# A change to a kernel

A Trainium2 kernel in raw Bass. Each change is traced through the code before it is run; then its result is given, and at the end why.

## The inputs

From the reference program:

~~~python
D_MODEL = 1024
BATCH = 1
SEQ = 256
DEPTH = 2
HEAD_DIM = 64
MIX_WIDTH = D_MODEL
A_HEADS = 4
DIFF_QK_DIM = HEAD_DIM // 2
DIFF_V_DIM = HEAD_DIM
B_HEADS = 6
C_HEADS = 6
DILATED_PATTERNS = ((128, 1), (512, 4), (2048, 16))
Q_BLOCK = 128
ROPE_THETA = 10000.0
D_FF = 2816
CONV_WIDTH = 3
NORM_EPS = 1e-6
SUBLN_EPS = 1e-5
FORGET_BIAS_INIT = 4.0
A_Q = A_HEADS * 2 * DIFF_QK_DIM
A_K = A_HEADS * 2 * DIFF_QK_DIM
A_V = A_HEADS * DIFF_V_DIM
B_W = B_HEADS * HEAD_DIM
C_W = C_HEADS * HEAD_DIM
IN_COLS = A_Q + A_K + A_V + 3 * B_W + 3 * C_W + C_HEADS
GRID_W = 64
EPS = 1e-6
NA_HEADS = 6
NA_WIN_H = 8
NA_WIN_W = 16
A_WIDTH = NA_HEADS * HEAD_DIM
MLA_HEADS = 6
MLA_Q_RANK = 256
MLA_KV_RANK = 128
MLA_NOPE = 64
MLA_ROPE = 32
MLA_QK = MLA_NOPE + MLA_ROPE
MLA_V = 64
B_WIDTH = MLA_HEADS * MLA_V
CONV_GROUPS = 4
CONV_CH = CONV_GROUPS * HEAD_DIM
CONV_W = 3
C_WIDTH = CONV_CH
D_MIX = A_WIDTH + B_WIDTH + C_WIDTH
IN_COLS_2 = sum(IN_SIZES)
N_EXPERTS = 16
EXPERT_FF = 1024
def setup_inputs(seed=0):
    out = dict(first_inputs(seed))
    for name, value in second_inputs(seed + 1).items():
        if name != "x":
            out[name + "_2"] = value
    return out
def setup_inputs(seed=0):
    import zlib
    import numpy as np
    out = dict(_drawn_inputs(seed))
    spreads = {}
    factors = {'g_attn': 3.952,
     'diff_lambda': 3.565,
     'subln_g': 5.825,
     'g_mlp': 3.276,
     'conv_b': 4.23,
     'q_norm_a_2': 3.117,
     'k_norm_a_2': 3.32,
     'cq_norm_2': 3.652,
     'q_norm_b_2': 3.806,
     'k_norm_b_2': 3.653,
     'b_router_2': 8.0}
    for name, (base, spread) in spreads.items():
        noise = np.random.default_rng([zlib.crc32(name.encode()), seed]).standard_normal(out[name].shape)
        drawn = base * np.exp(spread * noise) if base else spread * noise
        out[name] = jnp.asarray(drawn.astype(out[name].dtype))
    for name, factor in factors.items():
        out[name] = (out[name] * factor).astype(out[name].dtype)
    return out
~~~

## The kernel

This version passes the check below. Parts that the changes do not touch are left out, as marked.

~~~python
import math
import numpy as np
import concourse.bass as bass
from concourse import mybir
from contextlib import ExitStack
F32 = mybir.dt.float32
ALU = mybir.AluOpType
ACT = mybir.ActivationFunctionType
AX = mybir.AxisListType
P = 128
T = 256
NC_ = T // P
D = 1024
KD = D // P
DEPTH = 2
N = 512
HD = 64
AH, BH, CH = 4, 6, 6
# ... lines 19 to 25 left out
EXP, CAP, EFF = 16, 32, 1024
EG = 4
GRID = 64
# ... lines 29 to 35 left out
SLOTS = 6
# ... lines 37 to 69 left out
def _b1_tiles():
    tiles = MODS_FIRST[:]
    for l in range(DEPTH):
# ... lines 73 to 79 left out
        for n, t in enumerate(steps):
            tiles.append(t)
            if LAGS[l] <= n < len(late) + LAGS[l]:
                tiles.append((late[n - LAGS[l]][0], "mod", late[n - LAGS[l]][1]))
# ... lines 84 to 88 left out
B1_SHIFT = -B1_N % SLOTS
# ... lines 90 to 95 left out
G_TILES = 3 * KD
GROUPS = EXP // EG
B2_N = B2_HEAD + GROUPS * G_TILES
PAIR = 2
G_SLOTS = SLOTS + PAIR
G_PAIRS = G_SLOTS // PAIR
UNITS = KD // PAIR
GROUP_UNITS = G_TILES // PAIR
assert G_TILES % G_SLOTS == 0 and SLOTS == 6 and B2_HEAD == SLOTS + PAIR and KD % PAIR == 0
# ... lines 105 to 120 stand in the diff
      "kn": (28, 1)}
NC2 = 29
NCOLS = 2 * NC1 + 8 + 2 * NC2 + 8
R1 = {"fb": (0, 6), "lam": (6, 128)}
NR1 = 134
# ... lines 126 to 131 stand in the diff
FIRST_C = PAIRS1.index(("C", 0))
QK_BLOCK = {"A": (0, 2), "B": (4, 7), "C": (10, 13)}
# ... lines 134 to 147 left out
B2_COUNT = {
# ... lines 149 to 161 left out
    "b2_router_done": 2, "b2_router_read": 2,
    "b2_logits_done": 2, "b2_logits_ready": 2, "b2_affinity_exps": 2, "b2_affinity_ready": 2,
# ... lines 164 to 170 stand in the diff
}
NORMS1 = 2 * DEPTH
# ... lines 173 to 183 left out
ONCE = ("cols_loaded", "x_loaded", "first_tab_loaded", "b1_head_loaded0", "b1_head_loaded1", "b1_head_loaded2", "rows_loaded", "gate_bias", "csil", "rpb_loaded",
        "rpb_copied", "router_loaded", "pads_cleared", "fin_gain", "fin_sumsq", "fin_mean", "fin_rstd", "fin_scaled", "out_stored")
MISCOUNT = []
class Count:
    def __init__(self, sems, turn, counts, step, block=0):
        self.sems, self.turn, self.counts, self.step, self.block = sems, turn, counts, step, block
        self.sent, self.last = {}, None
    def at(self, name, k):
        if self.turn is None:
            return self.sems[name], k
        per = self.counts[name]
        if name in SHARED_COUNT:
            return self.sems[name], sum(per[:self.turn + self.block]) + k
        return self.sems[name], (sum(per[:self.turn]) if isinstance(per, tuple) else self.turn * per) + k
    def up(self, name=None):
        name = name or self.step
        self.sent[name] = self.sent.get(name, 0) + 1
        self.last = (name, self.sent[name])
        return self.sems[name]
    def own(self):
        return self.at(*self.last)
    def end(self):
        for name, n in self.sent.items():
            per = self.counts[name]
            at_ = self.turn + self.block if name in SHARED_COUNT else self.turn
            if n != (per[at_] if isinstance(per, tuple) else per):
                MISCOUNT.append((name, self.turn, n, per))
def two_blocks(nc, a, out):
    ctx = ExitStack()
    with ctx:
        def sb(name, shape):
# ... lines 215 to 227 stand in the diff
        gbuf = extra[:, 7168:10240]
        spare = sb("spare", [P, 2816])
# ... lines 230 to 232 left out
        sc = sb("sc", [P, 768])
        ps = [ctx.enter_context(nc.psum_tensor(f"ps{i}", [P, N], F32)) for i in range(8)]
        small = {}
        at = [0]
# ... lines 237 to 240 left out
        csil = sm_("csil", 8)
# ... lines 242 to 261 left out
        gmix = sm_("gmix", 8)
# ... lines 263 to 282 left out
        kgain = sm_("kgain", 2)
        sgain = sm_("sgain", 1)
# ... lines 285 to 291 stand in the diff
        tri = tb("tri")
        causal, mult = tb("causal"), tb("mult")
# ... lines 294 to 314 left out
        xk = wide[:, 0:2048].rearrange("p (c k q) -> p c k q", c=2, k=KD)
# ... lines 316 to 318 left out
        xsT = wide[:, 2048:3072].rearrange("p (k s) -> p k s", k=KD)
# ... lines 320 to 331 left out
        sems = {}
# ... lines 333 to 335 left out
        arrived = [ctx.enter_context(nc.semaphore(f"slot_loaded{i}")) for i in range(SLOTS + 2)]
        def b1_slot(t):
            return (t + B1_SHIFT) % SLOTS
        def b2_slot(t):
            return t % SLOTS
        def pair_slot(n):
            return SLOTS + 1 if n == G_PAIRS else (2, 4, SLOTS, 0)[(n if n < G_PAIRS else n - 1) % G_PAIRS]
        def pair_before(n):
            return n - G_PAIRS - 1 if n <= 2 * G_PAIRS else n - G_PAIRS
        seen = [0] * (SLOTS + 2)
        B1_ARR, B2_ARR, G_ARR = [], [], []
        for t, tile in enumerate(B1_TILES):
            seen[b1_slot(t)] += 32 if tile[1] == "up" else 16
            B1_ARR.append(seen[b1_slot(t)])
        for l in range(DEPTH):
            for t, (kind, j) in enumerate(B2_TILES):
                seen[b2_slot(t)] += 48 if kind == "small" else 16 * len(IN2_TILES[j][1]) if kind == "in" else 16
# ... lines 353 to 359 stand in the diff
        def b2_loaded(L, t):
            return arrived[b2_slot(t)], B2_ARR[L * B2_HEAD + t]
        def g_loaded(L, g, j):
            if isinstance(g, int):
                n = (g * G_TILES + j) // PAIR
                return arrived[pair_slot(n)], G_ARR[L][n]
            n = (G_TILES + j) // PAIR
            per = 16 * G_TILES // G_SLOTS
            return arrived[pair_slot(n)], g * per + (G_ARR[L][n] - per)
        def b1_used(t):
            return SLOTS + t + 1
        def b2_used(L, t):
            return L * B2_N + (B1_N + SLOTS + t + 1)
        def g_used(L, g, j):
            return g * G_TILES + (L * B2_N + B1_N + B2_HEAD + SLOTS + j + 1)
# ... lines 375 to 378 left out
        def pair_at(n):
            i = pair_slot(n)
            return extra[:, 0:PAIR * TILE] if i == SLOTS else ring[:, i:i + PAIR, :].rearrange("p s m -> p (s m)")
        def unit_long(n):
            q = n % GROUP_UNITS
            if q // UNITS == 2:
                return q % UNITS < UNITS // 2
            return n >= GROUP_UNITS or q >= UNITS + UNITS // 2
        def unit_part(n):
            r = n % UNITS
            if unit_long(n):
                e, k = EG // 2 * (r % 2), 2 * PAIR * (r // 2)
                return range(e, e + EG // 2), range(k, k + 2 * PAIR)
            return range(EG), range(PAIR * r, PAIR * (r + 1))
        def expert_at(n, e, k, o):
            es, ks = unit_part(n)
# ... lines 395 to 410 stand in the diff
        def down_weights(l, j):
            v = slot_at(B1_AT[(l, "down", j)]).rearrange("p (g e n m) -> p e n g m", g=2, e=2, n=2)
# ... lines 413 to 456 left out
                return tile_done, b1_used(B1_AT[(1, "up", j)])
# ... lines 458 to 493 left out
        def x_ready(L, c, n):
            if L == 0:
                return sems["b1_mlp_added"], 4 * (DEPTH - 1) + 2 * c + n + 1
# ... lines 497 to 499 left out
        def _(sp):
            bias = a["b_mod"].rearrange("l (s d) -> l s d", s=6)
            sp.dma_start(cols[:, :], a["cols"]).then_inc(sems["cols_loaded"], 16)
            def mod_tile(t):
                L, _, j = B1_TILES[t]
                src = a["w_mod"][L, :, j * N:(j + 1) * N].rearrange("(k p) n -> p k n", p=P)
                sp.dma_start(slot_at(t).rearrange("p (k n) -> p k n", k=KD), src).then_inc(arrived[b1_slot(t)], 16)
            def half_in(i, ks, sem):
                t = FAST + i
                src = a["w_in"][0, :, IN1_ORDER[i] * N:(IN1_ORDER[i] + 1) * N].rearrange("(k p) n -> p k n", p=P)
                sp.dma_start(slot_at(t).rearrange("p (k n) -> p k n", k=KD)[:, ks, :], src[:, ks, :]).then_inc(sem, 16)
            mod_tile(0)
            sp.dma_start(tab[:, 0:FIRST_TAB], a["tab"][:, 0:FIRST_TAB]).then_inc(sems["first_tab_loaded"], 16)
# ... lines 513 to 517 left out
            half_in(2, slice(0, 4), sems["b1_head_loaded2"])
            mod_tile(2)
# ... lines 520 to 526 stand in the diff
            sp.dma_start(rows[:, :], a["rows"].to_broadcast([P, NROWS])).then_inc(sems["rows_loaded"], 16)
            sp.dma_start(gates.rearrange("p (i n) m -> p i (n m)", i=2),
                         bias[0:1, 2::3, :].to_broadcast([P, 2, D])).then_inc(sems["gate_bias"], 16)
            for t, (L, kind, j) in enumerate(B1_TILES):
                if t < FAST + HALVED:
                    continue
                if (L, kind, j) == (0, "up", 4):
                    sp.wait_ge(sems["rpb_loaded"], 16)
                    sp.dma_start(copies.rearrange("l h c m -> (l h) c m"),
                                 rpad[0:84, :].unsqueeze(1).to_broadcast([84, GRID, P])).then_inc(sems["rpb_copied"], 16)
                    sp.dma_start(router[:, 0:DEPTH * KD * EXP].rearrange("p (l k n) -> p l k n", n=EXP, k=KD),
# ... lines 538 to 548 left out
                sem = arrived[b1_slot(t)]
# ... lines 550 to 559 left out
                elif kind == "up":
                    for half in range(2):
                        o = half * DFF + j * 256
                        src = a["w_up"][L, :, o:o + 256].rearrange("(k p) n -> p k n", p=P)
                        sp.dma_start(d8[:, :, half * 256:half * 256 + 256], src).then_inc(sem, 16)
# ... lines 565 to 570 left out
            for L in range(DEPTH):
                s = Count(sems, L, COUNTS, None, DEPTH)
                def head_tile(t):
# ... lines 574 to 576 left out
                    else:
                        sp.wait_ge(tile_done, g_used(L - 1, 0, GROUPS * G_TILES - 1 - PAIR * (3 - t // 2)))
                    dst = slot2(t)
                    sem = arrived[b2_slot(t)]
# ... lines 581 to 587 left out
                    elif kind == "out":
                        src = a["w_out_2"][L, :, j * N:(j + 1) * N].rearrange("(k p) n -> p k n", p=P)
# ... lines 590 to 597 left out
                def pair_rows(n):
                    g, q = n // GROUP_UNITS, n % GROUP_UNITS
                    w = (a["w_gate_2"], a["w_up_2"], a["w_down_2"])[q // UNITS]
                    es, ks = unit_part(n)
                    first = L * EXP + g * EG + es[0]
                    return w[first:first + len(es)].rearrange("e (p k) n -> p e k n", k=KD)[:, :, ks[0]:ks[0] + len(ks), :]
# ... lines 604 to 612 stand in the diff
                for t in range(SLOTS):
                    head_tile(t)
                sp.wait_ge(sems["b1_mlp_added"], 4 * DEPTH)
# ... lines 616 to 618 left out
                for c in range(2):
                    for r in range(2):
                        for key_row in range(4):
                            src = rel[:, 3 - (2 * c + r) + key_row, 63:63 + 127 * GRID]\
                                .rearrange("h (c m) -> c h m", m=127)[:, :, 0:GRID]
                            dst = nbias[r * 64:(r + 1) * 64, :, c, key_row * GRID:(key_row + 1) * GRID]
# ... lines 625 to 630 stand in the diff
                sp.wait_ge(*s.at("b2_taps_ready", 1))
                pair(1)
# ... lines 633 to 641 left out
                once_part(2)
                sp.wait_ge(*s.at("b2_slots_flipped", 1))
# ... lines 644 to 650 stand in the diff
            for c in range(2):
                sp.wait_ge(*x_ready(DEPTH, c, 1))
# ... lines 653 to 655 left out
        def _(pe):
            mm = nc.tensor.matmul
            pe.sem_inc(tile_done, SLOTS)
            def by_chunk(k, c):
                return xn[:, c, k * P:(k + 1) * P]
            def score(s, pre, mp, m, keys):
                if m >= 2:
                    pe.wait_ge(*s.at("att_max_ready", m - 1))
                for c in range(2):
                    o, n = keys[c]
                    last = mm(ps[4 + m % 2][:, o:o + n], mp["q"][:, c * P:(c + 1) * P], mp["k"][:, 0:n],
# ... lines 667 to 686 left out
            mix = [Count(sems, l, COUNTS, None, DEPTH) for l in range(DEPTH)]
# ... lines 688 to 704 left out
            for L in range(DEPTH):
# ... lines 706 to 762 left out
                if L == 0:
                    pe.wait_ge(sems["csil"], 1)
# ... lines 765 to 787 left out
                def qk_flip(u):
                    if u >= 2:
                        pe.wait_ge(*s.at("b1_qk_ready", u - 1))
                    for i in range(4):
                        b, c = 2 * u + i // 2, i % 2
                        kind, o = ("A", b) if b < 4 else ("B", b - 4) if b < 10 else ("C", b - 10)
                        col = B1_Q[kind] + o * P
                        last = nc.tensor.transpose(ps[6 + u % 2][:, i * P:(i + 1) * P],
# ... lines 796 to 802 stand in the diff
                        last = mm(ps[5][o:o + 32, 0:T], fgate[:, w:w + 32], h8[:, k, :], start=k < 4, stop=k >= 4)
                    last.then_inc(s.up("b1_gate_done"), 1)
                def gate_fold():
                    pe.wait_ge(*s.at("b1_gate_read", 1))
                    for c in range(2):
                        last = mm(ps[5][:, T + CH * c:T + CH * (c + 1)], fsum[:, c * P:(c + 1) * P], tb("fold")[:, 0:CH],
                                  start=True, stop=True)
                    last.then_inc(s.up("b1_gate_folded"), 1)
                def score1(p):
                    if p >= 2:
                        pe.wait_ge(*s.at("att_max_ready", 2 * p - 2))
                    if PAIRS1[p][0] == "C":
                        for e in range(2):
                            hd = 2 * PAIRS1[p][1] + e
                            pick = ident[32 * e:32 * e + CH, 32 * e + hd:32 * e + hd + 1].to_broadcast([CH, P])
                            mm(ps[(4, 0)[p % 2] + e][:, 0:P + T], pick, crow[32 * e:32 * e + CH, :], start=True, stop=False)
                    for c, (o, n) in enumerate(CAUSAL_KEYS):
                        for e in range(2):
                            h = half1(p, e)
                            v = slice(h["at"], h["at"] + h["n"])
                            last = mm(ps[(4, 0)[p % 2] + e][:, o:o + n], qkT[v, h["q"], c * P:(c + 1) * P], qkT[v, h["k"], 0:n],
# ... lines 824 to 1013 left out
                def up(j, o, n):
                    wt = slot_at(B1_AT[(L, "up", j)]).rearrange("p (k n) -> p k n", k=KD)
                    for half in (1, 0):
                        for f in range(2):
                            for k in range(KD):
                                w = half * 256 + f * P
                                last = mm(ps[2 * (j % 2) + half][:, f * T + o:f * T + o + n], wt[:, k, w:w + P],
                                          h8[:, k, o:o + n], start=k == 0, stop=k == KD - 1)
                    if o + n == T:
                        last.then_inc(tile_done, 1)
# ... lines 1024 to 1110 left out
            for L in range(DEPTH):
# ... lines 1112 to 1304 left out
                for i in range(4):
                    mm(ps[7][:, :], ident, tab[:, 0:N], start=True, stop=True)
                pe.wait_ge(*s.at("b2_slots_ready", 1))
                mm(ps[5][:, 0:1], ones, ones[:, 0:1], start=True, stop=True)
                for c in range(2):
                    last = nc.tensor.transpose(ps[5][:, c * EXP:(c + 1) * EXP], rcum[0:EXP, c * P:(c + 1) * P],
                                               ident[0:EXP, 0:EXP])
# ... lines 1312 to 1314 left out
                def group(g):
                    s = Count(sems, L * GROUPS + g, COUNTS, "g_dve_step")
# ... lines 1317 to 1331 stand in the diff
                                for n in range(2):
                                    for e in es:
                                        last = mm(ps[bank + n][e * CAP:(e + 1) * CAP, :],
                                                  lhs[:, k, e * CAP:(e + 1) * CAP], expert_at(n0, e, k, n * N),
                                                  start=k == 0, stop=k == KD - 1)
                                if n0 == 0:
                                    last.then_inc(tile_done, 1)
# ... lines 1339 to 1347 stand in the diff
                    for c in range(2):
                        last = nc.tensor.transpose(ps[6][:, c * P:(c + 1) * P],
                                                   selG[:, c, :, :].rearrange("p e s -> p (e s)"), ident)
                    last.then_inc(s.up("g_weights_flipped"), 1)
                    experts(0, xsT, 0, range(1, UNITS))
                    experts(1, xsT, 2)
                    pe.wait_ge(*s.at("g_hidden_ready", 2))
                    for hf in range(2):
                        for q in range(4):
                            k = 4 * hf + q
                            last = nc.tensor.transpose(ps[4 + hf][:, q * P:(q + 1) * P],
                                                       hid.rearrange("p (q k) -> p k q", k=KD)[:, k, :], ident)
# ... lines 1360 to 1366 left out
                    for i in range(4):
                        c, n = i // 2, i % 2
                        mm(ps[4 - 2 * c + n][:, :], pgT[:, c, :], ysb[:, n * N:(n + 1) * N], start=True, stop=True)\
# ... lines 1370 to 1375 left out
        def _(act):
            av = nc.scalar.activation
            act.wait_ge(sems["pads_cleared"], 4)
# ... lines 1379 to 1385 stand in the diff
                    v = sm[:, m % 3, keys[c][0]:keys[c][0] + keys[c][1]]
                    i = av(v, v, ACT.Exp, bias=nmx[:, 2 * m + c:2 * m + c + 1],
# ... lines 1388 to 1395 left out
            def square(n, c, h):
                v = slice(h * N, (h + 1) * N)
# ... lines 1398 to 1405 left out
            for L in range(DEPTH):
# ... lines 1407 to 1463 left out
                def product_copies(r):
                    act.wait_ge(*in_done(s, 1, r))
                    for n in range(2):
                        o = (2 * r + n) * N
                        av(proj1[:, 0, o:o + N], ps[in_bank(1, r)][:, :], ACT.Copy).then_inc(s.up("b1_proj_by_act"), 1)
# ... lines 1469 to 1540 left out
                for j in range(UPT):
# ... lines 1542 to 1546 left out
                    av(pT[:, j % 2, :], sm[:, j % 2, :], ACT.Silu).then_inc(s.up("b1_up_by_act"), 1)
                if L == DEPTH - 1:
                    act.wait_ge(*s.at("b1_product_ready", UPT))
                    act.wait_ge(sems["gate_bias"], 48)
                    act.dma_start(gfin, a["g_final"].to_broadcast([P, D])).then_inc(sems["gate_bias"], 16)
# ... lines 1552 to 1560 left out
            mix = [Count(sems, l, COUNTS, "act_step", DEPTH) for l in range(DEPTH)]
# ... lines 1562 to 1576 left out
            act.wait_ge(sems["fin_gain"], 1)
# ... lines 1578 to 1583 left out
            for L in range(DEPTH):
# ... lines 1585 to 1657 left out
                for u in range(3):
                    act.wait_ge(*s.at("b2_block_flipped", u + 3))
                    for i in range(2):
                        b = 2 * u + i
                        src = ps[6 + u % 2][:, i * T:(i + 1) * T]
                        if b < 3:
                            av(qT[:, b, :], src, ACT.Copy, scale=c2(L, "qn")).then_inc(s.up("b2_block_ready" if i else None), 1)
# ... lines 1665 to 1710 left out
                def evac_rows(c):
                    act.wait_ge(*s.at("b2_x_flipped", 2 * c + 5))
                    for k in range(4):
                        av(h8[:, k, c * P:(c + 1) * P], ps[4 - 4 * c][:, k * P:(k + 1) * P], ACT.Copy,
                           scale=c2(L, "norm_ffn", k)).then_inc(s.up("b2_x_by_act" if k == 3 else None), 1)
# ... lines 1716 to 1718 left out
                def ffn_norm(c):
                    act.wait_ge(*s.at("b2_ffn_rstd", c + 1))
                    av(xk[:, c, :, :].rearrange("p k q -> p q k"), x[:, c, :].rearrange("p (q k) -> p q k", k=KD),
# ... lines 1722 to 1736 left out
                ffn_norm(0)
                ffn_norm(1)
# ... lines 1739 to 1745 stand in the diff
                        i.then_inc(s.up("g_rows_by_act" if q == 3 else None), 1)
                    act.wait_ge(*s.at("g_weights_flipped", 1))
# ... lines 1748 to 1750 left out
                    for n in range(2):
                        av(hid[:, n * N:(n + 1) * N], ps[n][:, :], ACT.Silu).then_inc(s.up("g_gate_silu"), 1)
# ... lines 1753 to 1756 left out
                    av(ysb[:, 0:N], ps[6][:, :], ACT.Copy).then_inc(s.up("g_result_by_act"), 1)
                    s.end()
        @block.gpsimd
        def _(pool):
            gp = nc.gpsimd
            def inv_root(s, n, inv, eps, name, src=ss, dst=rs, tmp=tmp28):
# ... lines 1763 to 1767 left out
                gt(dst[:, 0:n], tmp[:, 0:n], tb("half")[:, 0:n], ALU.pow).then_inc(s.up(name), 1)
            gp.memset(rpad[:, :], 0.0).then_inc(sems["pads_cleared"], 1)
            gp.memset(fgate[:, DEPTH * KD * CH:DEPTH * KD * CH + 32 - CH], 0.0).then_inc(sems["pads_cleared"], 1)
            gp.memset(router[:, DEPTH * KD * EXP:(DEPTH * KD + 1) * EXP], 0.0).then_inc(sems["pads_cleared"], 1)
# ... lines 1772 to 1776 left out
                    gp.tensor_tensor(rsn[:, c:c + 1], sst[:, c:c + 1], tb("half")[:, 0:1], ALU.pow)\
# ... lines 1778 to 1801 left out
                return gp.tensor_tensor(dst, src, tb("half")[:, 0:n], ALU.pow)
# ... lines 1803 to 1805 left out
            for L in range(DEPTH):
                s = Count(sems, L, COUNTS, "pool_step", DEPTH)
# ... lines 1808 to 1850 left out
        def _(dve):
            tt, ts, stt = nc.vector.tensor_tensor, nc.vector.tensor_scalar, nc.vector.scalar_tensor_tensor
            cp = nc.vector.tensor_copy
            nc.vector.memset(ssm, 0.0).then_inc(sems["pads_cleared"], 1)
            def settle(s):
                dve.wait_ge(*s.own())
                cp(pad[:, 0:1], tb("half")[:, 0:1]).then_inc(s.up(), 1)
# ... lines 1858 to 1877 left out
            mix = [Count(sems, l, COUNTS, "dve_step", DEPTH) for l in range(DEPTH)]
# ... lines 1879 to 1891 left out
            def norm_stream(n, c):
# ... lines 1893 to 1896 left out
                ts(xn[:, c, :], x[:, c, :], rsn[:, c:c + 1], 32.0, ALU.mult, ALU.mult).then_inc(stream.up("b1_normed"), 1)
# ... lines 1898 to 1907 left out
            dve.wait_ge(sems["csil"], 1)
            for L in range(DEPTH):
                s = Count(sems, L, COUNTS, "dve_step")
                def accumulate(q, ks=range(KD)):
# ... lines 1912 to 1918 left out
                    if ks[0] == 0:
                        ts(acc[:, q % 2, :], wt[:, 0, :], csil[:, 0:1], None, ALU.mult).then_inc(s.up(), 1)
# ... lines 1921 to 1951 left out
                def half_gain(o):
                    dve.wait_ge(*s.own())
                    stt(acol[:, o:o + 4], modc[:, 8 + o:12 + o], 1.0, cc1(0, "g_attn", o, 4), ALU.add, ALU.mult)\
                        .then_inc(s.up("b1_gain_ready"), 1)
                    dve.wait_ge(*s.own())
                if L == 0:
# ... lines 1958 to 1963 left out
                    for k in range(4):
                        ts(h8[:, k, P:T], ps[6][:, k * P:(k + 1) * P], acol[:, k:k + 1], modc[:, k:k + 1], ALU.mult, ALU.add)\
# ... lines 1966 to 1971 left out
                    for c in range(2):
                        for k in (6, 7):
# ... lines 1974 to 1980 stand in the diff
                    tt(lamt.rearrange("p (a d) -> p a d", a=2), lr[:, :, 0, :], lr[:, :, 1, :], ALU.mult)\
                        .then_inc(s.up(), 1)
# ... lines 1983 to 1985 left out
                    ts(sgain, cc1(L, "subln"), lcur[:, 1:2], None, ALU.mult).then_inc(s.up(), 1)
                def lam():
# ... lines 1988 to 2049 left out
                def forget_gate():
# ... lines 2051 to 2053 left out
                    tt(f3, ps[5][:, T:T + 2 * CH].rearrange("p (c h) -> p c h", c=2), fb, ALU.add).then_inc(s.up(), 1)
                    dve.wait_ge(*s.own())
                    ts(fa, fz, -1.0, 0.0, ALU.mult, ALU.max).then_inc(s.up(), 1)
# ... lines 2057 to 2110 left out
                if L == 0:
                    for i, j in enumerate(IN1_ORDER):
# ... lines 2113 to 2118 left out
                        cp(proj1[:, 1, j * N:j * N + w], ps[6 if i == 2 else 2 * (i % 2) + 1][:, 0:w]).then_inc(s.up("b1_proj_by_dve"), 1)
# ... lines 2120 to 2180 left out
                for p in range(NP1 + 1):
# ... lines 2182 to 2185 left out
                    if p == NP1:
                        dve.wait_ge(*s.at("b1_heads_flipped", 1))
                        ts(h8[:, 0, :], ps[4][:, 0:T], sgain, None, ALU.mult).then_inc(s.up("b1_heads_by_dve"), 1)
# ... lines 2189 to 2214 left out
                    dve.wait_ge(tile_done, b1_used(B1_AT[(L, "up", j)]))
# ... lines 2216 to 2238 left out
                    dve.wait_ge(tile_done, b1_used(B1_AT[(1, "up", 1)]))
# ... lines 2240 to 2332 left out
                if L == 0:
                    mod_out(EARLY[L] + UPT + 2 - LAGS[L])
                    ab(1, 0, "g_attn")
                    ab(1, 1, "g_mlp")
# ... lines 2337 to 2341 left out
                def add(c, n, name=None, op=ALU.add):
                    xv = x[:, c, n * N:(n + 1) * N]
                    tt(xv, xv, tmp, op).then_inc(s.up(name), 1)
                def down_done(m):
# ... lines 2346 to 2352 stand in the diff
                        dve.wait_ge(*b1_loaded(B1_AT[(1, "in", n)]))
                    tt(w[0][1], w[1][1], w[0][1], ALU.subtract).then_inc(s.up("b1_summed"), 1)
# ... lines 2355 to 2378 left out
                else:
                    dve.wait_ge(sems["fin_gain"], 1)
# ... lines 2381 to 2397 left out
            for L in range(DEPTH):
# ... lines 2399 to 2404 left out
                ts(kgain, tb("rows64"), c2(L, "kn"), None, ALU.mult).then_inc(s.up(), 1)
# ... lines 2406 to 2410 left out
                def latent_mean(q, scratch):
# ... lines 2412 to 2418 left out
                    ts(v, v, 1.0 / MQK, 1e-6, ALU.mult, ALU.add).then_inc(s.up("b2_latent_mean"), 1)
# ... lines 2420 to 2462 left out
                for c in range(2):
# ... lines 2464 to 2468 left out
                    ts(v, v, 1.0 / HD, 1e-6, ALU.mult, ALU.add).then_inc(s.up("b2_head_mean"), 1)
# ... lines 2470 to 2484 left out
                def mask2(m):
# ... lines 2486 to 2494 left out
                    else:
                        ts(dst, src, mp["scale"], None, ALU.mult).then_inc(s.up(), 1)
# ... lines 2497 to 2545 left out
                def evac_rows(c):
                    dve.wait_ge(*s.at("b2_x_flipped", 2 * c + 6))
                    for k in range(4, 8):
                        ts(h8[:, k, c * P:(c + 1) * P], ps[5 - 4 * c][:, (k - 4) * P:(k - 3) * P],
                           c2(L, "norm_ffn", k), None, ALU.mult).then_inc(s.up("b2_x_by_dve" if k == 7 else None), 1)
# ... lines 2551 to 2599 left out
                ts(sel, work, 0.0, None, ALU.is_lt).then_inc(s.up(), 1)
                dve.wait_ge(*s.own())
                nc.vector.tensor_tensor_scan(cum, ones[0:EXP, 0:1].to_broadcast([EXP, T]), sel, 0.0,
# ... lines 2603 to 2609 left out
                with dve.Fori(0, GROUPS) as g:
                    s = Count(sems, L * GROUPS + g, COUNTS, "g_dve_step")
                    s3 = slot.rearrange("p (c e) -> p c e", c=2)
                    io = tb("iota").unsqueeze(1).to_broadcast([P, EG, CAP])
                    for c in range(2):
                        tt(selP[:, c, :, :], s3[:, c, bass.ds(g * EG, EG)].unsqueeze(2).to_broadcast([P, EG, CAP]),
                           io, ALU.is_equal).then_inc(s.up("g_chosen" if c else None), 1)
                    dve.wait_ge(*s.own())
                    for c in range(2):
# ... lines 2619 to 2628 stand in the diff
                        hv = hid[:, n * N:(n + 1) * N]
                        tt(hv, ps[2 + n][:, :], hv, ALU.mult).then_inc(s.up("g_hidden_ready"), 1)
# ... lines 2631 to 2634 left out
                    cp(ysb[:, N:2 * N], ps[7][:, :]).then_inc(s.up("g_result_by_dve"), 1)
                    for i in range(4):
                        dve.wait_ge(*s.at("g_scatter_done", i + 1))
                        c, n = i // 2, i % 2
                        xv = x[:, c, n * N:(n + 1) * N]
# ... lines 2640 to 2643 left out
def table():
    t = np.zeros((P, NTAB), np.float32)
    def put(name, v):
        o, n = TAB[name]
        t[:, o:o + n] = v.reshape(v.shape[0], n)
# ... lines 2649 to 2666 left out
    def angles(dim, kind):
# ... lines 2668 to 2672 left out
        for fn, name in ((np.cos, "cos"), (np.sin, "sin")):
            v = np.zeros((P, TAB[name + kind][1]), np.float32)
            v[:, 0:dim] = fn(ang).astype(np.float32).reshape(P, dim)
# ... lines 2676 to 2680 left out
    for name, v in (("invC", [1 / 256, 1 / 128] * 2), ("invN", [1 / 384, 1 / 256, 1 / 384] * 2),
                    ("inv64", [1 / HD] * 24), ("inv96", [1 / MQK] * 24), ("invD", [1 / D] * 2), ("eps5", [1e-5] * 8),
                    ("eps6", [1e-6] * 28), ("half", [-0.5] * 28)):
        put(name, np.tile(np.array(v, np.float32)[None, :], (P, 1)))
    put("rows64", (p[:, None] // 64 == np.arange(2)[None, :]).astype(np.float32))
    li = [0.8 - 0.6 * math.exp(-0.3 * layer) for layer in range(DEPTH)]
    put("fold", (p[:, None] % 32 == np.arange(EXP)[None, :]).astype(np.float32))
    put("lead", (p % 32 == 0).astype(np.float32)[:, None])
    put("lam", np.tile(np.array([v for x in li for v in (-x, 1.0 - x)], np.float32)[None, :], (P, 1)))
    return t
def kernel(**inputs):
    import numpy as _np
    import concourse.bacc as _bacc
    from concourse.bass_utils import run_bass_kernel_spmd as _run
# ... lines 2695 to 2712 stand in the diff
        "rows": _np.ascontiguousarray(_np.concatenate(rows).reshape(1, NROWS)),
        "rpb": _np.ascontiguousarray(i["rpb_2"][:, :, 4:11, :].reshape(DEPTH * NAH * 7, 31)),
        "g_final": i["g_final"].reshape(1, D),
    }
    for n in ("w_mod", "b_mod", "w_in", "w_out", "w_up", "w_down", "w_in_2", "w_out_2", "w_uq_2", "w_ukv_2",
              "w_router_2", "conv_w_2"):
        arrays[n] = i[n]
    for n in ("w_gate_2", "w_up_2", "w_down_2"):
        arrays[n] = i[n].reshape(DEPTH * EXP, D, EFF)
# ... lines 2722 to 2727 left out
~~~

## The check

Each version is built for the chip and then run in the instruction-level simulator with its race detector on. The run must end, and the outputs must be finite and agree with the reference within bounds. A version can fail by a data race, a semaphore race, a deadlock, NaN or inf, wrong values, a read of memory that it has not written, or a refusal by the build. The simulator fills memory that was never written with NaN and refuses most reads of bytes that still belong to an earlier tile.

## Change 1, to the kernel above

~~~diff
--- before.py
+++ after.py
@@ -105,16 +105,17 @@
 TAB = {}
 def _tab():
     at = 0
-    for name, n in (("E", 384), ("ones", P), ("half", 28), ("lead", 1), ("causal", 384), ("mult", 384), ("tri", T), ("colmask", GRID),
-                    ("cosA", 64), ("sinA", 64), ("cosB", 128), ("sinB", 128), ("cosM", 64), ("sinM", 64),
+    for name, n in (("E", 384), ("ones", P), ("half", 28), ("lead", 1), ("colmask", GRID), ("cosM", 64), ("sinM", 64),
                     ("iota", CAP), ("fold", EXP), ("invN", 6), ("inv64", 24), ("invC", 4), ("inv96", 24), ("invD", 2), ("eps5", 8),
                     ("eps6", 28),
-                    ("lam", 4), ("rows64", 2)):
+                    ("lam", 4), ("rows64", 2),
+                    ("causal", 384), ("mult", 384), ("tri", T), ("cosA", 64), ("sinA", 64), ("cosB", 128), ("sinB", 128)):
         TAB[name] = (at, n)
         at += n
     return at
 NTAB = _tab()
-FIRST_TAB = TAB["causal"][0]
+FIRST_TAB = TAB["colmask"][0]
+B1_TAB = TAB["causal"][0]
 C1 = {"g_attn": (0, 8), "g_mlp": (8, 8), "b_mod": (16, 48), "conv_w": (64, 66), "conv_b": (130, 22), "subln": (152, 1)}
 NC1 = 153
 C2 = {"norm_mix": (0, 8), "norm_ffn": (8, 8), "out_norm": (16, 8), "cq": (24, 2), "ckv": (26, 1), "qn": (27, 1),
@@ -126,6 +127,8 @@
 R2 = {"qnb": (0, 96), "knb": (96, 96), "router": (192, 16)}
 NR2 = 208
 NROWS = 2 * NR1 + 2 * NR2
+NLIVE = 8 + 2 * NC2 + 8
+NFG = DEPTH * KD * CH + 32 - CH
 HEADS_AT = {6: 4, 7: 5, 8: 6, 9: 7}
 PAIRS1 = [("A", i) for i in range(AH)] + [("B", i) for i in range(BH // 2)] + [("C", i) for i in range(CH // 2)]
 NP1 = len(PAIRS1)
@@ -164,7 +167,7 @@
     "b2_affinity_flipped": 2, "b2_slots_ready": 1, "b2_slots_flipped": 1, "b2_bias_ready": 1,
 }
 G_COUNT = {
-    "g_dve_step": 5, "g_act_step": 3, "g_chosen": 1, "g_weighted": 1, "g_rows_done": 2, "g_rows_by_dve": 1,
+    "g_dve_step": 4, "g_act_step": 3, "g_chosen": 1, "g_weighted": 1, "g_rows_done": 3, "g_rows_by_dve": 2,
     "g_rows_by_act": 1, "g_weights_flipped": 1, "g_weights_ready": 1, "g_gate_silu": 2, "g_hidden_ready": 2,
     "g_hidden_flipped": 2, "g_hidden_by_dve": 1, "g_hidden_by_act": 1, "g_result_by_act": 1, "g_result_by_dve": 1,
     "g_scatter_done": 4, "g_scatter_added": 4,
@@ -215,13 +218,15 @@
             return ctx.enter_context(nc.sbuf_tensor(name, shape, F32))
         ring = sb("ring", [P, SLOTS, TILE])
         router = sb("router", [P, DEPTH * KD * EXP + EXP])
-        fgate = sb("fgate", [P, DEPTH * KD * CH + 32 - CH])
         x = sb("x", [P, NC_, D])
         hT = sb("hT", [P, 2048])
-        tab = sb("tab", [P, NTAB])
-        cols = sb("cols", [P, NCOLS])
-        rows = sb("rows", [P, NROWS])
-        rpad = sb("rpad", [P, 128])
+        tab = sb("tab", [P, B1_TAB])
+        fixed = sb("fixed", [P, NCOLS + NTAB - B1_TAB + P + NFG + NROWS])
+        o = NCOLS + NTAB - B1_TAB
+        cols, tab1 = fixed[:, 0:NCOLS], fixed[:, NCOLS:o]
+        rpad, fgate, rows = fixed[:, o:o + P], fixed[:, o + P:o + P + NFG], fixed[:, o + P + NFG:o + P + NFG + NROWS]
+        after_b1 = fixed[:, 80:80 + PAIR * EFF]
+        assert NLIVE <= 80 and 80 + PAIR * EFF <= o + P + NFG + 2 * NR1
         wide = sb("wide", [P, 6160])
         extra = sb("extra", [P, 10240])
         qk = extra[:, 0:7168]
@@ -285,7 +290,7 @@
         assert at[0] <= 768
         def tb(name):
             o, n = TAB[name]
-            return tab[:, o:o + n]
+            return tab[:, o:o + n] if o < B1_TAB else tab1[:, o - B1_TAB:o - B1_TAB + n]
         E = tb("E")
         ident = E[:, P:2 * P]
         ones = tb("ones")
@@ -353,7 +358,7 @@
                 B2_ARR.append(seen[b2_slot(t)])
             G_ARR.append([])
             for n in range(GROUPS * G_TILES // PAIR):
-                seen[pair_slot(n)] += 64 if n == G_PAIRS else 32 if n == G_PAIRS + 1 else 16
+                seen[pair_slot(n)] += 80 if n == G_PAIRS else 32 if n == G_PAIRS + 1 else 16
                 G_ARR[l].append(seen[pair_slot(n)])
         def b1_loaded(t):
             return arrived[b1_slot(t)], B1_ARR[t]
@@ -395,16 +400,21 @@
             i, q = e - es[0], k - ks[0]
             if pair_slot(n) == SLOTS + 1:
                 return once[i][:, q * EFF + o:q * EFF + o + N]
+            if n == G_PAIRS + 1 and i == EG - 1:
+                return after_b1[:, q * EFF + o:q * EFF + o + N]
             return pair_at(n)[:, (i * len(ks) + q) * EFF + o:(i * len(ks) + q) * EFF + o + N]
+        def row_bank(k):
+            return 7 if k < 2 else 4 + k // 4
         def cc1(l, name, i=0, n=1):
             o, _ = C1[name]
-            return cols[:, l * NC1 + o + i:l * NC1 + o + i + n]
+            o += NLIVE + l * NC1
+            return cols[:, o + i:o + i + n]
         def r1(l, name):
             o, n = R1[name]
             return rows[:, l * NR1 + o:l * NR1 + o + n]
         def c2(l, name, i=0, n=1):
             o, _ = C2[name]
-            o += 2 * NC1 + 8 + l * NC2
+            o += 8 + l * NC2
             return cols[:, o + i:o + i + n]
         def down_pairs(j):
             return 2 if 4 * j + 4 <= FCH else 1
@@ -520,7 +530,8 @@
             mod_tile(3)
             for i in range(HALVED):
                 half_in(i, slice(4, 8), arrived[b1_slot(FAST + i)])
-            sp.dma_start(tab[:, FIRST_TAB:NTAB], a["tab"][:, FIRST_TAB:NTAB]).then_inc(sems["rows_loaded"], 16)
+            sp.dma_start(tab[:, FIRST_TAB:B1_TAB], a["tab"][:, FIRST_TAB:B1_TAB]).then_inc(sems["rows_loaded"], 16)
+            sp.dma_start(tab1, a["tab"][:, B1_TAB:NTAB]).then_inc(sems["rows_loaded"], 16)
             for l in range(DEPTH):
                 sp.dma_start(fgate[:, l * KD * CH:(l + 1) * KD * CH].rearrange("p (k n) -> p k n", k=KD),
                              a["w_in"][l, :, IN1:IN1 + CH].rearrange("(k p) n -> p k n", p=P)).then_inc(sems["rows_loaded"], 16)
@@ -604,9 +615,13 @@
                 def pair(n):
                     sp.dma_start(pair_at(n).rearrange("p (e m) -> p e m", e=len(unit_part(n)[0])),
                                  pair_rows(n).rearrange("p e k n -> p e (k n)")).then_inc(arrived[pair_slot(n)], 16)
-                def row_part(n, i):
-                    sp.dma_start(pair_at(n).rearrange("p (e k m) -> p e k m", e=EG, k=PAIR)[:, :, i, :], pair_rows(n)[:, :, i, :])\
-                        .then_inc(arrived[pair_slot(n)], 16)
+                def row_part(i):
+                    n = G_PAIRS + 1
+                    sp.dma_start(pair_at(n).rearrange("p (e k m) -> p e k m", e=EG, k=PAIR)[:, 0:EG - 1, i, :],
+                                 pair_rows(n)[:, 0:EG - 1, i, :]).then_inc(arrived[pair_slot(n)], 16)
+                def early_part():
+                    sp.dma_start(after_b1, pair_rows(G_PAIRS + 1)[:, EG - 1, :, :].rearrange("p k n -> p (k n)"))\
+                        .then_inc(arrived[SLOTS + 1], 16)
                 def once_part(e):
                     sp.dma_start(once[e], pair_rows(G_PAIRS)[:, e, :, :].rearrange("p k n -> p (k n)"))\
                         .then_inc(arrived[SLOTS + 1], 16)
@@ -625,6 +640,7 @@
                             sp.dma_start(dst, src).then_inc(sems["b2_bias_loaded"], 16)
                 for t in range(SLOTS, B2_HEAD):
                     head_tile(t)
+                early_part()
                 sp.wait_ge(tile_done, b2_used(L, 3))
                 pair(0)
                 sp.wait_ge(tile_done, b2_used(L, 5))
@@ -644,7 +660,7 @@
                 once_part(3)
                 for i in range(PAIR):
                     sp.wait_ge(tile_done, g_used(L, 0, i))
-                    row_part(G_PAIRS + 1, i)
+                    row_part(i)
                 for n in range(G_PAIRS + 2, GROUPS * G_TILES // PAIR):
                     sp.wait_ge(tile_done, g_used(L, 0, PAIR * pair_before(n) + PAIR - 1))
                     pair(n)
@@ -796,7 +812,7 @@
                                                    proj1[:, c, col:col + P], ident)
                     last.then_inc(s.up("b1_qk_flipped"), 1)
                 def gate_sums():
-                    pe.wait_ge(sems["rows_loaded"], 64)
+                    pe.wait_ge(sems["rows_loaded"], 80)
                     pe.wait_ge(sems["pads_cleared"], 4)
                     for k in range(KD):
                         o, w = 32 * (k % 4), (L * KD + k) * CH
@@ -1317,15 +1333,20 @@
                     def select(ks):
                         for k in ks:
                             for c in range(2):
-                                last = mm(ps[4 + k // 4][:, k % 4 * P:(k % 4 + 1) * P], xk[:, c, k, :],
+                                last = mm(ps[row_bank(k)][:, k % 4 * P:(k % 4 + 1) * P], xk[:, c, k, :],
                                           selP[:, c, :, :].rearrange("p e s -> p (e s)"), start=c == 0, stop=c == 1)
                         return last
                     def experts(part, lhs, bank, units=range(UNITS)):
                         for r in units:
                             q = part * UNITS + r
+                            if q == GROUP_UNITS - 1:
+                                for i in range(5):
+                                    mm(ps[0][:, :], ident, tab[:, 0:N], start=True, stop=True)
                             n0 = (g if isinstance(g, int) else 1) * GROUP_UNITS + q
                             es, ks = unit_part(n0)
                             pe.wait_ge(*g_loaded(L, g, PAIR * q))
+                            if n0 == 1:
+                                pe.wait_ge(*s.at("g_rows_by_dve", 2))
                             if q < UNITS and ks[0] == 4:
                                 pe.wait_ge(*s.at("g_rows_by_act", 1))
                             for k in ks:
@@ -1339,9 +1360,10 @@
                             if n0:
                                 last.then_inc(tile_done, PAIR)
                     pe.wait_ge(*s.at("g_chosen", 1))
-                    select(range(4)).then_inc(s.up("g_rows_done"), 1)
+                    select(range(2)).then_inc(s.up("g_rows_done"), 1)
+                    select(range(2, 4)).then_inc(s.up("g_rows_done"), 1)
                     select(range(4, 6))
-                    pe.wait_ge(*s.at("g_rows_by_dve", 1))
+                    pe.wait_ge(*s.at("g_rows_by_dve", 1 if isinstance(g, int) else 2))
                     experts(0, xsT, 0, range(1))
                     select(range(6, 8)).then_inc(s.up("g_rows_done"), 1)
                     pe.wait_ge(*s.at("g_weighted", 1))
@@ -1379,7 +1401,7 @@
             act.dma_start(rpad[0:84, 48:79], a["rpb"]).then_inc(sems["rpb_loaded"], 16)
             act.wait_ge(sems["cols_loaded"], 16)
             act.wait_ge(sems["pads_cleared"], 4)
-            av(csil, cols[:, 2 * NC1:2 * NC1 + 8], ACT.Silu).then_inc(sems["csil"], 1)
+            av(csil, cols[:, 0:8], ACT.Silu).then_inc(sems["csil"], 1)
             def exps(s, pre, m, keys):
                 act.wait_ge(*s.at("att_max_ready", m + 1))
                 for c in range(2):
@@ -1739,7 +1761,7 @@
                 s.end()
                 with act.Fori(0, GROUPS) as g:
                     s = Count(sems, L * GROUPS + g, COUNTS, "g_act_step")
-                    act.wait_ge(*s.at("g_rows_done", 2))
+                    act.wait_ge(*s.at("g_rows_done", 3))
                     for q in range(4):
                         k = 4 + q
                         i = av(xsT[:, k, :], ps[5][:, q * P:(q + 1) * P], ACT.Copy, scale=c2(L, "norm_ffn", k))
@@ -1974,7 +1996,7 @@
                             v = h8[:, k, c * P:(c + 1) * P]
                             ts(v, v, acol[:, k:k + 1], modc[:, k:k + 1], ALU.mult, ALU.add)\
                                 .then_inc(stream.up("b1_stream_by_dve"), 1)
-                    dve.wait_ge(sems["rows_loaded"], 64)
+                    dve.wait_ge(sems["rows_loaded"], 80)
                 lcur = tb("lam")[:, 2 * L:2 * L + 2]
                 def lam_dots():
                     lr = r1(L, "lam").rearrange("p (a b d) -> p a b d", a=2, b=2)
@@ -2346,7 +2368,7 @@
                     dve.wait_ge(*down_block(s, L, m))
                     return ps[DOWN_BANK[m]][:, :]
                 if L == DEPTH - 1:
-                    tt(gmix, c2(0, "norm_mix", 0, 8), cols[:, NCOLS - 8:NCOLS], ALU.mult).then_inc(sems["fin_gain"], 1)
+                    tt(gmix, c2(0, "norm_mix", 0, 8), cols[:, NLIVE - 8:NLIVE], ALU.mult).then_inc(sems["fin_gain"], 1)
                 if L == 0:
                     w = in_weights(0)
                     for n in range(2):
@@ -2619,10 +2641,11 @@
                         tt(selG[:, c, :, :], selP[:, c, :, :],
                            a3[:, c, bass.ds(g * EG, EG)].unsqueeze(2).to_broadcast([P, EG, CAP]),
                            ALU.mult).then_inc(s.up("g_weighted" if c else None), 1)
-                    dve.wait_ge(*s.at("g_rows_done", 1))
                     for q in range(4):
-                        ts(xsT[:, q, :], ps[4][:, q * P:(q + 1) * P], c2(L, "norm_ffn", q), None, ALU.mult)\
-                            .then_inc(s.up("g_rows_by_dve" if q == 3 else None), 1)
+                        if q % 2 == 0:
+                            dve.wait_ge(*s.at("g_rows_done", q // 2 + 1))
+                        ts(xsT[:, q, :], ps[row_bank(q)][:, q * P:(q + 1) * P], c2(L, "norm_ffn", q), None, ALU.mult)\
+                            .then_inc(s.up("g_rows_by_dve" if q % 2 else None), 1)
                     dve.wait_ge(*s.at("g_gate_silu", 2))
                     dve.wait_ge(tile_done, g_used(L, g, 2 * KD - 1))
                     for n in range(2):
@@ -2695,18 +2718,17 @@
     i = {k: _np.asarray(v) for k, v in inputs.items()}
     def col(v):
         return v.reshape(-1, P).T
-    cols, rows = [], []
+    cols, cols1, rows = [col(i["c"])], [], []
     for l in range(DEPTH):
-        cols += [col(i[n][l]) for n in ("g_attn", "g_mlp", "b_mod", "conv_w", "conv_b")]
-        cols.append(_np.concatenate([i["subln_g"][l], i["subln_g"][l]]).reshape(P, 1))
+        cols1 += [col(i[n][l]) for n in ("g_attn", "g_mlp", "b_mod", "conv_w", "conv_b")]
+        cols1.append(_np.concatenate([i["subln_g"][l], i["subln_g"][l]]).reshape(P, 1))
         rows += [i["forget_bias"][l], i["diff_lambda"][l].reshape(-1)]
-    cols.append(col(i["c"]))
     for l in range(DEPTH):
         cols += [col(i["norm_mix_2"][l]), i["norm_ffn_2"][l].reshape(P, KD)]
         cols += [col(i[n][l]) for n in ("out_norm_2", "cq_norm_2", "ckv_norm_2")]
         cols += [_np.concatenate([i[n][l], i[n][l]]).reshape(P, 1) for n in ("q_norm_a_2", "k_norm_a_2")]
         rows += [i["q_norm_b_2"][l], i["k_norm_b_2"][l], i["b_router_2"][l]]
-    cols.append(col(i["g_final"]))
+    cols += [col(i["g_final"]), *cols1]
     arrays = {
         "x": i["x"], "tab": table(),
         "cols": _np.ascontiguousarray(_np.concatenate(cols, axis=1)),
~~~

### Trace

1. Hunks in order.
 - Table: seven block-1 entries move to the end; `FIRST_TAB` and `B1_TAB` change.
 - `NLIVE`, `NFG` are added. `G_COUNT`: `g_dve_step` 4, `g_rows_done` 3, `g_rows_by_dve` 2.
 - SBUF: `fgate`, `cols`, `rows`, `rpad` and the table tail share `fixed`; `after_b1` overlays it; `tb` picks a tensor.
 - `seen` for pair `G_PAIRS` becomes 80. `expert_at`, `row_bank`, `cc1`, `c2` get new addresses.
 - SP: the table load splits; `row_part` covers three experts; `early_part` is new. `rows_loaded` waits become 80.
 - PE: `select` uses bank 7 for k<2; waits are split; five filler matmuls go to bank 0.
 - ACT: `csil` source and `g_rows_done` 3. DVE: gain columns and split row copies. Host: column order.

2. Table offsets. E 384 + ones 128 + half 28 + lead 1 = 541 = `FIRST_TAB`, as before. colmask, cosM, sinM bring 733; iota 765, fold 781, invN 787, inv64 811, invC 815, inv96 839, invD 841, eps5 849, eps6 877, lam 881, rows64 883 = `B1_TAB`. The tail is 384+384+256+64+64+128+128 = 1408. `tb` subtracts `B1_TAB` for the tail, so every name finds its bytes. The fillers' `tab[:, 0:N]` ends at 512, inside the first load.

3. Layout of `fixed`: cols 0..380, tab1 380..1788, rpad 1788..1916, fgate (96+26=122) 1916..2038, rows from 2038. `after_b1` is 80..2128. Live block-2 rows begin at 2038+268 = 2306, and live columns end at 74. The overlay therefore touches block-1 columns, the table tail, rpad, fgate and 90 columns of layer-0 rows. Total SBUF does not grow; four tensors and the table tail became pieces of one.

4. Does the host agree with `c2` and `cc1`? The host writes c (8), 2×29 block-2 columns, g_final (8) = 74, then 2×153. `c2` adds `8 + l * NC2`, `cc1` adds `NLIVE + l * NC1`, `csil` reads 0:8, and the final gain reads 66:74. All match, and 74+306 = 380.

5. `rows_loaded`. Increments: tab rest, tab1, two fgate loads, rows: 5×16 = 80. Both printed waits say 80, the full sum, which the Trainium skill's DMA page requires before all the data may be taken as landed. Other readers' waits, if any, are in left-out lines.

6. Is the old content of the overlay dead when `early_part` writes? In layer 0, SP has passed `sp.wait_ge(sems["b1_mlp_added"], 4 * DEPTH)`, and `early_part` follows it on that queue. Those 8 increments are the last MLP additions of block 1. Convolution columns, norms, masks, rope tables and forget-gate data all feed results that lead into them. rpad is read by SP's `copies` DMA, whose completion is `rpb_copied`; its wait is in a left-out line. The block-2 reads in print name cosM-side entries, `ident`, `tab[:, 0:N]`, iota, rows64, half and ones; `mask2` is partly left out, and no printed block-2 line reads causal, mult, tri or cosA/B.

7. Layer 1 rewrites `after_b1`. Head tiles 4 and 5 wait `g_used(L - 1, 0, 95 - 2 * (3 - 2))`, that is, 94 of the 96 expert tiles of layer 0 used. Unit 5, the only reader, has then finished. The wait precedes `early_part` on SP's queue.

8. Semaphore of `after_b1`. It arrives on `arrived[7]`: four `once_part`s plus this DMA, 5×16 = 80 per layer. Unit 5 itself waits on slot 2's semaphore: `pair_slot(5)` = index 4%4 = 0, slot 2. Does PE see the early DMA? Unit 4 comes first in `experts(1, ...)` and waits on `arrived[7]` at 80 (160 in layer 1), the full sum. Unit 5 follows on PE, so the data is ordered. Layer 1 increments start only after layer 0's wait has passed (step 7). In the hardware loop n0 ≥ 12, so neither special address is chosen.

9. Shapes of unit 5. `unit_long(5)`: q//4 = 1, q < 6, n < 12, so false; experts 0..3, k 2..3. Expert 3 reads `after_b1[:, q*1024+o : +512]`, at most 2048. `early_part` writes (k n) in that layout. `row_part(i)` writes experts 0..2 at (e·2+i)·1024 of slot 2, as `expert_at` reads. Its total is 2×16 = 32, unchanged. `row_part(0)` waits for `tile_done` after unit 0's k=0, `row_part(1)` after k=1: each overwrites used columns only.

10. Row banks. k=0,1 go to bank 7 columns 0..255; k=2,3 to bank 4 columns 256..511; k=4..7 to bank 5. DVE reads `ps[row_bank(q)][:, q*P...]`, the same columns. Each k's two matmuls start and stop before the next k, so the bank-wide bit clear of `start` spoils nothing open.

11. Can PE collide with DVE? DVE reads bank 7 after `g_rows_done` 1 while PE writes bank 4; it reads bank 4 after count 2 while PE writes bank 5 or bank 0. Different banks do not collide under the Trainium skill's PSUM page. Bank 7 is next written by the down product, after PE's `g_rows_by_dve` wait. From the preceding group, bank 7 is read by `cp(ysb[:, N:2 * N], ps[7])`; DVE then does the scatter additions and only afterwards raises `g_chosen`, which PE awaits. Before group 0, PE already writes bank 7 in the passing fillers. ACT reads bank 5 after count 3, when k=6,7 are done.

12. Are rows ready for the experts? Group 0 unit 0 uses k 0,1: `g_rows_by_dve` 1 covers q=0,1. Unit 1 uses k 2,3 and has `if n0 == 1` wait 2. Unit 2 has ks[0]=4 and waits for ACT. In looped groups unit 12 is long, k 0..3, and the wait is 2. Later units inherit that wait on PE's queue. DVE writing xsT rows 2,3 during unit 0 is disjoint from rows 0,1.

13. Counts. DVE steps: selP c=0, selG c=0, q=0, q=2 = 4. `g_rows_by_dve`: q=1,3 = 2. PE raises `g_rows_done` three times. ACT waits 3. All equal `G_COUNT`, so turn offsets such as turn·3+k hold. No cycle: DVE's second wait needs only `select(range(2, 4))`, which PE issues before its own wait.

14. Fillers at q=11 write bank 0. ACT's Silu of bank 0 preceded `g_hidden_ready` 2, which PE waited for before the transposes and the down product. The next real writes to bank 0 start at k=0 with `start`, so the filler values vanish. Operands are SBUF fp32 with a 512-column output: legal.

15. Weighing. The riskiest new access is the `after_b1` DMA over retired constants, closed by the `b1_mlp_added` wait before and the 80-count on `arrived[7]` at unit 4 after. What remains is a hidden block-2 reader or a stale `rows_loaded` count in left-out lines; nothing printed suggests either. The forecast is a pass.

Verdict before the run: it passes the check (chance of passing: 87 in 100).

### Result

The version passed the check. It also gave the right result on a Trainium2 chip.

## Why change 1 passed

A near version failed with a data race:

~~~text
PsumBankConflict: PSUM bank conflict (core 0): DVE READ(ps4) and the earlier PE WRITE(ps4) both use PSUM bank 4, partitions 0-31, and nothing orders them: the earlier instruction is PE instruction #2445 and engine DVE is only synchronized with PE instructions through #2441.
Prior Instruction I-3690 :  PE Matmult out=[dt.float32@ps4_set+384:[[512, 128], [1, 128]]] in=[dt.float32@spare_set+128:[[2816, 128], [1, 128]], dt.float32@wide_set+1408:[[6160, 128], [1, 128]]] start_tensor_calc=False stop_tensor_calc=True tile_size=(128, 128) tile_position=(0, 0)  update:S[g_rows_done]++1
[cut]
~~~

From that version to this one:

~~~diff
--- before.py
+++ after.py
@@ -404,4 +404,6 @@
                 return after_b1[:, q * EFF + o:q * EFF + o + N]
             return pair_at(n)[:, (i * len(ks) + q) * EFF + o:(i * len(ks) + q) * EFF + o + N]
+        def row_bank(k):
+            return 7 if k < 2 else 4 + k // 4
         def cc1(l, name, i=0, n=1):
             o, _ = C1[name]
@@ -1332,5 +1334,5 @@
                         for k in ks:
                             for c in range(2):
-                                last = mm(ps[4 + k // 4][:, k % 4 * P:(k % 4 + 1) * P], xk[:, c, k, :],
+                                last = mm(ps[row_bank(k)][:, k % 4 * P:(k % 4 + 1) * P], xk[:, c, k, :],
                                           selP[:, c, :, :].rearrange("p e s -> p (e s)"), start=c == 0, stop=c == 1)
                         return last
@@ -2643,5 +2645,5 @@
                         if q % 2 == 0:
                             dve.wait_ge(*s.at("g_rows_done", q // 2 + 1))
-                        ts(xsT[:, q, :], ps[4][:, q * P:(q + 1) * P], c2(L, "norm_ffn", q), None, ALU.mult)\
+                        ts(xsT[:, q, :], ps[row_bank(q)][:, q * P:(q + 1) * P], c2(L, "norm_ffn", q), None, ALU.mult)\
                             .then_inc(s.up("g_rows_by_dve" if q % 2 else None), 1)
                     dve.wait_ge(*s.at("g_gate_silu", 2))
~~~

The easiest place to break is the split row copy. PE now raises `g_rows_done` after `select(range(2))` and goes straight on to `select(range(2, 4))`, with no wait for DVE. On count 1, DVE starts reading the first rows, so those reads can overlap the second pair's writes.

`return 7 if k < 2 else 4 + k // 4` keeps this safe: rows 0 and 1 go to bank 7, rows 2 and 3 to bank 4. DVE reads the same banks through `ps[row_bank(q)]`.

The near version used bank 4 for all four rows. Its message names a DVE read of `ps4` against PE #2445, while DVE was synchronized only through #2441. The four matmuls after that, #2442 to #2445, are k=2 and k=3, two values of c each. The printed `ps4_set+384` and `wide_set+1408` (1024 + 3·128) give k=3, c=1. The DVE read is likely q=0 or q=1, since it had only count 1.

The rule is in the message and in the Trainium skill's PSUM page: two engines may not use one bank and quadrant at once, even in disjoint columns.

Bank 7 is free again because DVE finishes `cp(ysb[:, N:2 * N], ps[7][:, :])` before the next group's `g_chosen`.

The trace in hindsight. The forecast was right. Steps 10 and 11 decided it, by finding the bank split and the two counts.

Step 11 has a false list: "it reads bank 4 after count 2 while PE writes bank 5 or bank 0". `ps[bank + n]` with n of 0 and 1 also writes bank 1, and the transposes of `selG` write bank 6. None is bank 4, so the conclusion stands. The clause before it is short too: while DVE reads bank 7, PE may also be writing bank 5, since `select(range(4, 6))` follows with no wait; that is not bank 7 either.

Step 6 has two slips. No printed block-2 line reads `cosM` or `sinM`; they appear only in the table's layout. The 8 increments of `b1_mlp_added` count both layers, four each, as `4 * (DEPTH - 1)` in `x_ready` shows, so only the last four are block 1's last MLP additions; waiting for 8 still covers them.

Step 6 also rested partly on left-out lines, for the `rpb_copied` wait and the hidden readers of the moved tables. Step 11 rested on them for the down product's call. The pass shows no fault there on the runs made, in the simulator and on the chip.

To carry over. To carry over: when a producer's signal is split so that a reader starts earlier, check that the rows still being written lie in a different PSUM bank or quadrant from the rows being read, or that their writes wait for the reads; disjoint columns of one bank and quadrant are not enough.
